# A change to a kernel

A Trainium2 kernel in Tile. Each change is traced through the code before it is run; then its result is given, and at the end why.

## The inputs

From the reference program:

~~~python
D_MODEL = 1024
BATCH = 1
SEQ = 512
DEPTH = 1
GRID_W = 64
CTX_LEN = 256
N_MIX_GROUPS = 4
D_GROUP = D_MODEL // N_MIX_GROUPS
D_MIX = N_MIX_GROUPS * D_GROUP
A_HEADS = 4
A_QK = 32
A_V = D_GROUP // A_HEADS
Q_BLOCK = 128
ROPE_BASE = 10000.0
B_HEADS = 4
B_DIM = D_GROUP // B_HEADS
WIN_R = 8
WIN_C = 16
POOL_SIZES = (2, 4, 8, 16)
POOL_CH = D_GROUP // len(POOL_SIZES)
HY_CH = D_GROUP
HY_ORDER = 2
HY_SHORT = 3
HY_BANDS = 16
HY_EMB = 1 + 2 * HY_BANDS
HY_HIDDEN = 64
HY_SIN_FREQ = 1.0
HY_MIN_DECAY = math.log(1e-2) / 1.5
HY_MAX_DECAY = math.log(1e-2) / 0.3
D_IN = 2 * A_HEADS * 2 * A_QK + A_HEADS * A_V + 3 * B_HEADS * B_DIM + D_GROUP + (HY_ORDER + 1) * HY_CH
N_EXPERTS = 16
N_EXPERT_GROUPS = 4
TOPK_GROUPS = 1
TOP_K = 2
D_EXPERT = 512
EPS = 1e-6
F32 = jnp.float32
ATTN_HEADS = 8
KV_HEADS = 2
Q_PER_KV = ATTN_HEADS // KV_HEADS
HEAD_DIM = 64
D_ATTN = ATTN_HEADS * HEAD_DIM
D_KV = KV_HEADS * HEAD_DIM
WINDOW = 128
BLOCK = 128
NUM_BUCKETS = 32
D_SSM = 512
def setup_inputs(seed=0):
    out = dict(first_inputs(seed))
    for name, value in second_inputs(seed + 1).items():
        if name != "x":
            out[name + "_2"] = value
    return out
def setup_inputs(seed=0):
    import zlib
    import numpy as np
    out = dict(_drawn_inputs(seed))
    spreads = {}
    factors = {'a_lambda': 8.0,
     'b_rpb': 8.0,
     'norm_gain_2': 8.0,
     'b_gate_2': 8.0,
     'attn_sink_2': 8.0,
     'rel_bias_table_2': 3.624,
     'ssm_a_re_2': 64.0,
     'ssm_a_im_2': 47.6,
     'ssm_log_dt_2': 49.744,
     'ssm_b_re_2': 64.0,
     'ssm_b_im_2': 64.0,
     'ssm_c_re_2': 64.0,
     'ssm_c_im_2': 64.0,
     'b_glu_2': 39.57}
    for name, (base, spread) in spreads.items():
        noise = np.random.default_rng([zlib.crc32(name.encode()), seed]).standard_normal(out[name].shape)
        drawn = base * np.exp(spread * noise) if base else spread * noise
        out[name] = jnp.asarray(drawn.astype(out[name].dtype))
    for name, factor in factors.items():
        out[name] = (out[name] * factor).astype(out[name].dtype)
    return out
~~~

## The kernel

This version passes the check below. Parts that the changes do not touch are left out, as marked.

~~~python
import math
from contextlib import ExitStack
import concourse.bass as bass
import concourse.tile as tile
from concourse import mybir
from concourse._compat import with_exitstack
F32 = mybir.dt.float32
F32R = mybir.dt.float32r
BF16 = mybir.dt.bfloat16
I32 = mybir.dt.int32
AF = mybir.ActivationFunctionType
ALU = mybir.AluOpType
AX = mybir.AxisListType
PSUM = bass.MemoryType.PSUM
DRAM = bass.MemoryType.DRAM
P = 128
S = 512
# ... lines 18 to 37 left out
def _host(i):
# ... lines 39 to 47 left out
    a["vec"] = np.concatenate(vec, axis=1)
# ... lines 49 to 59 left out
    a["hy_b"] = np.stack([f("hy_f_b1")[0], f("hy_f_b2")[0]], axis=1)
# ... lines 61 to 72 left out
    a["w_in_2"] = np.concatenate([w[:, 1280 + sp], w[:, 512:768], w[:, hp], w[:, 768 + hp], w[:, 1792 + sp],
                                  w[:, 2304:]], axis=1)
# ... lines 75 to 82 left out
def _split(x):
    import numpy as np
    x = np.asarray(x, np.float32)
    hi = (x.view(np.uint32) & np.uint32(0xFFFFF000)).view(np.float32)
    return hi, x - hi
def _consts():
# ... lines 89 to 100 left out
    ang = np.concatenate([(t // 64)[:, None] * inv, (t % 64)[:, None] * inv], axis=1)
# ... lines 102 to 127 left out
    lo, hi = math.log(1e-2) / 1.5, math.log(1e-2) / 0.3
    deltas = np.abs(np.linspace(lo, hi, 256))
# ... lines 130 to 134 left out
    for g, wd in enumerate((2, 4, 8, 16)):
# ... lines 136 to 147 left out
    a["wmask"] = np.tile(np.where(inw, 0.0, -1e30)[:, ::-1].astype(f4), (2, 1))
# ... lines 149 to 203 left out
def tile_model(ctx: ExitStack, tc: tile.TileContext, A, out):
    nc = tc.nc
    V, SC, G, SY, TE = nc.vector, nc.scalar, nc.gpsimd, nc.sync, nc.tensor
    root = ctx.enter_context(tc.tile_pool(name="root", bufs=1, reuse_waits="tile"))
    strm = ctx.enter_context(tc.tile_pool(name="strm", bufs=NRAW, reuse_waits="tile"))
    dram = ctx.enter_context(tc.tile_pool(name="dram", bufs=1, space=DRAM))
# ... lines 210 to 221 left out
        (eng or V).tensor_tensor(o, a, b, op=ALU.subtract)
    def add(o, a, b, eng=None):
        return (eng or V).tensor_tensor(o, a, b, op=ALU.add)
    def mul(o, a, b, eng=None):
        (eng or V).tensor_tensor(o, a, b, op=ALU.mult)
    def split(src, hi, lo):
        SC.copy(hi, src)
        sub(lo, src, hi.bitcast(F32))
    def mm3(ps, lh, ll, rh, rl, start, stop):
        TE.matmul(ps, lh, rh, start=start, stop=False)
        TE.matmul(ps, lh, rl, start=False, stop=False)
        TE.matmul(ps, ll, rh, start=False, stop=stop)
    wpool = []
    def raw_tile():
        return strm.tile([P, 2048], F32, tag="raw", name=nm("raw"), bufs=NRAW)
    def wpair(src, view):
        hi = wpool[-1].tile([P, 1024], F32R, tag="wh", name=nm("wh"))
        lo = wpool[-1].tile([P, 1024], F32R, tag="wl", name=nm("wl"))
        split(src, view(hi), view(lo))
        return view(hi), view(lo)
    def load_w(src, raw=None):
# ... lines 243 to 246 left out
        for h in range(2):
            hi, lo = wpair(raw[:, 1024 * h:1024 * h + 1024], lambda t: t)
            ws += [(hi[:, :512], lo[:, :512]), (hi[:, 512:], lo[:, 512:])]
        return ws
    def bf_stack(pool, src, rows, cols):
        st = pool.tile([P, cols], F32, name=nm("stk"))
# ... lines 253 to 269 left out
        raw = raw_tile()
# ... lines 271 to 274 left out
        raw = raw_tile()
# ... lines 276 to 285 left out
    big = ctx.enter_context(tc.tile_pool(name="big", bufs=1, reuse_waits="tile"))
    NB = 7
    bn = [0]
    def slot(dt, view=None, **kw):
        bn[0] += 1
        t = big.tile([P, 2048], dt, tag="r8", name=f"r8_{bn[0]}", bufs=NB)
        return t.rearrange(view, **kw) if view else t
    def nm(s="t"):
        bn[0] += 1
        return f"{s}{bn[0]}"
    ph1 = ExitStack()
    hh = [slot(F32R, "p (k t) -> p k t", k=4) for _ in range(2)]
    hl = [slot(F32R, "p (k t) -> p k t", k=4) for _ in range(2)]
# ... lines 299 to 304 left out
    def ada_mm(kc, ps, raw, row=None, alone=False):
# ... lines 306 to 309 left out
    def ada_end(b, ps, bias, pt=None):
        G.memset(bias, 0.0)
        for j in range(4):
            c = b * 2048 + 512 * j
            SY.dma_start(bias[32 * j:32 * j + 2], A["ada_b"][0:1, c:c + 512].partition_broadcast(2).rearrange("p o f -> p (o f)"))
        add(bias, bias, ps[:, :512])
        if b:
            for j in range(4):
                SY.dma_start(modd[b - 1][j:j + 1], bias[32 * j:32 * j + 1])
            return
        for i in range(4):
            TE.transpose(pt[:, P * i:P * i + P], bias[:, P * i:P * i + P], ident)
        v = pt[:, :512].rearrange("p (i a h r) -> p a h i r", i=4, a=2, h=2)
# ... lines 323 to 328 left out
    def chain(*gens):
        for g in gens:
            yield from g
    def take(gen, n=1):
        for _ in range(n):
            next(gen, None)
    def drain(gen):
        for _ in gen:
            pass
# ... lines 338 to 350 left out
    def nyq_mm(ps, altc, vh, vl, alone):
        for n, (tt, v) in enumerate(((0, vh), (0, vl), (1, vh), (1, vl))):
# ... lines 353 to 356 left out
    wp1 = ExitStack()
    wpool.append(wp1.enter_context(tc.tile_pool(name="wp1", bufs=3, side="right", reuse_waits="tile")))
    with tc.tile_pool(name="pz", bufs=8, space=PSUM, reuse_waits="tile") as pz, \
            tc.tile_pool(name="fl", bufs=1, side="right", reuse_waits="tile") as fl, \
            tc.tile_pool(name="nrm", bufs=1, reuse_waits="tile") as nrm:
# ... lines 362 to 377 left out
        def ada_load(kc):
            araw.append(tbl_tile(0, F32).rearrange("p a b -> p (a b)") if kc % 3 == 2 else raw_tile())
# ... lines 380 to 403 left out
        for layer, w in ((0, fw1), (1, fw2)):
# ... lines 405 to 407 left out
            SC.activation(f, ps[0:64], AF.Identity, bias=fb[:, layer:layer + 1])
# ... lines 409 to 428 left out
        for i in range(6):
            jk = hl[i % 2][:, 0:2].rearrange("p k t -> p (k t)")
            SC.activation(jk, toks[i], AF.Square, accum_out=rs[:, i:i + 1])
        V.tensor_scalar(rs, rs, 1.0 / D, EPS, op0=ALU.mult, op1=ALU.add)
        SC.activation(rs, rs, AF.Sqrt)
        V.reciprocal(rs, rs)
# ... lines 435 to 437 left out
        sqs = [fl.tile([P, 2, 256], F32, name=nm("sqs")) for _ in range(2)]
# ... lines 439 to 450 left out
        def norm_gen():
# ... lines 452 to 456 left out
            for k in range(KC):
                for src, n, hi, lo, ab in ((xs, 4, hh[k // 4][:, k % 4], hl[k // 4][:, k % 4], AB1),
                                           (cx, 2, hch[:, k], hcl[:, k], AB1c)):
                    pt = bank0()
                    for i in range(n):
                        TE.transpose(pt[:, P * i:P * i + P], src[:, i, P * k:P * k + P], ident)
                    w = n * P
                    SC.activation(hi, pt[:, :w], AF.Identity, bias=ab[:, 1, k:k + 1], scale=ab[:, 0, k:k + 1])
                    f = fl.tile([P, 512], F32, tag="sinf" if n == 4 else "sink", name=nm("hf"))
                    V.scalar_tensor_tensor(f[:, :w], pt[:, :w], ab[:, 0, k:k + 1], hi.bitcast(F32),
                                           op0=ALU.mult, op1=ALU.subtract)
                    if n == 4:
                        V.tensor_scalar(lo, f[:, :w], ab[:, 1, k:k + 1], None, op0=ALU.add)
                    else:
                        SC.activation(lo, f[:, :w], AF.Identity, bias=ab[:, 1, k:k + 1])
                yield
        side = norm_gen()
        def rel_rows():
# ... lines 475 to 478 left out
            G.memset(rel[96:97], -1e30)
# ... lines 480 to 487 left out
        def filt_norms():
# ... lines 489 to 493 left out
            SC.activation(hyn[:, 4], nps[:, :4], AF.Sqrt, bias=epst, scale=0.5)
            mul(hyn[:, 5], hyn[:, 4], vec[:, V_HS:V_HS + 4])
            V.reciprocal(hyn[:, 4], hyn[:, 4])
# ... lines 497 to 508 left out
        fold = [fl.tile([P, 2, 2, 256], F32, name=nm("fold")) for _ in range(2)]
        phs = []
        def fold_filter(part, o):
            hl_ = slot(F32R) if o else fl.tile([P, 2048], F32R, tag="ph", name=nm("ph"))
            ph, pl = hl_.rearrange("p (a s t c) -> a p s t c", a=2, s=2, t=2)
            g = fold[o]
            for tt in (1, 0):
                add(g[:, 0, tt], filt[:, tt, o, part], filt[:, tt + 2, o, part])
                sub(g[:, 1, tt], filt[:, tt, o, part], filt[:, tt + 2, o, part])
                split(g[:, :, tt], ph[:, :, tt], pl[:, :, tt])
            phs.append((ph, pl))
        def spectrum(n, part, o, f2):
            ph, pl = phs[n]
            c0 = o * 512 + part * 256
            ko = fl.tile([P, 2, 256], F32, tag="ko", name=nm("ko"), bufs=2)
            for j in range(2):
                if n or f2:
                    take(side)
                ps = bank0()[:, :256]
                dft_mm(ps, tbls[part], part, 2 * f2 + j, ph, pl, dfx)
                SC.copy(ko[:, j], ps)
            dst = kspec[2 * f2:2 * f2 + 2, :, c0:c0 + 256].rearrange("f p c -> p f c")
            if f2 == 0 and part == 0:
                V.tensor_scalar_mul(ko[0:1, 0], ko[0:1, 0], 0.5)
                ps = bank0()[0:2, :256]
                nyq_mm(ps, altc, ph, pl, True)
# ... lines 535 to 543 left out
        for n, (part, o) in enumerate(steps):
            for f2 in range(2):
                spectrum(n, part, o, f2)
                if f2 == 0 and n < 3:
                    fold_filter(*steps[n + 1])
            if n < 2:
                (filt_norms, rel_rows)[n]()
        for _ in side:
            pass
    hys = ExitStack()
    hyp = hys.enter_context(tc.tile_pool(name="hyp", bufs=1, reuse_waits="tile"))
    hyu = hyp.tile([P, 6, 514], F32, name="hyu")
    pool_u = hyp.tile([P, 2, 544], F32, name="pool_u")
    G.memset(pool_u, 0.0)
    G.memset(hyu, 0.0)
    bones = const("bones", [P, P])
# ... lines 560 to 573 stand in the diff
            hi = hs[k // 4][:, k % 4] if isinstance(hs, list) else hs[:, k]
            lo = ls[k // 4][:, k % 4] if isinstance(ls, list) else ls[:, k]
            mm3(ps[:, :n], wh[:, k], wl[:, k], hi, lo, k == 0, k == KC - 1)
    w_in = A["w_in"]
    def t512(s):
        return tmp.tile([P, S], F32, tag="t512", name=nm(s), bufs=2)
    def qk_proj(his, los, col_k, col_q, roped, qscale, bank):
        late = []
        def rotate(ps, hi, lo):
            xr = t512("rx")
            SC.copy(xr, ps)
            def rest():
                p2 = pacc()
                TE.matmul(p2, perm, xr, start=True, stop=True)
# ... lines 588 to 591 left out
                split(xr, hi, lo)
            late.append(rest)
        for col, c0, isk in ((col_k, 0, True), (col_q, 768, False)):
            w = fm_chunk(w_in, col)
            for m in range(2):
                hi, lo = his[m][:, c0:c0 + S], los[m][:, c0:c0 + S]
# ... lines 598 to 601 left out
                if roped:
                    rotate(ps, hi, lo)
                elif isk:
                    split(ps, hi, lo)
                else:
                    xr = t512("rx")
                    SC.mul(xr, ps, qscale)
                    split(xr, hi, lo)
                if isk:
                    pc = bank()
                    proj(w[m], hch, hcl, pc, C)
                    split(pc[:, :C], his[m][:, S:768], los[m][:, S:768])
                yield
        return late
    def qk_tile(pool=tmp):
        return pool.tile([P, 1280], F32R, tag="qk", name=nm("qk"), bufs=4)
    stacks = []
    def stack_heads(hi, lo):
        for r0 in range(0, P, 32):
            t = qk_tile(qap if len(stacks) > 3 else tmp)
            r = slice(r0, r0 + 32)
            G.dma_start(t[0:32], hi[r])
            for o, k, q in ((32, hi, lo), (64, lo, hi)):
                G.dma_start(t[o:o + 32, :768], k[r, :768])
# ... lines 626 to 649 stand in the diff
        def load():
            if len(raws) < len(todo):
                b, kc = todo[len(raws)]
                raws.append(slot(F32))
                SY.dma_start(raws[-1], A["ada_w"][kc * P:(kc + 1) * P, b * 2048:(b + 1) * 2048])
        load()
        load()
        acc = None
        for i, (b, kc) in enumerate(todo):
            yield
            ps = pacc()
            ada_mm(0, ps, raws[i], kc, True)
            if kc == 0:
# ... lines 663 to 668 left out
    def ada_bias(b):
        bias = qap.tile([P, S], F32, tag="ab", name=nm("ab"))
        G.memset(bias, 0.0)
        for j in range(4):
            c = b * 2048 + 512 * j
            SY.dma_start(bias[32 * j:32 * j + 1], A["ada_b"][0:1, c:c + 512])
        return bias
    vt = tmp.tile([P, 6, 512], F32, name="vt")
    rps = ExitStack()
    with rps:
        rpool = rps.enter_context(tc.tile_pool(name="rp", bufs=1, reuse_waits="tile"))
# ... lines 680 to 683 left out
        qa = [[rpool.tile([P, 1280], F32R, name=nm("qa")) for _ in range(2)] for _ in range(2)]
        def qk_a():
            last = yield from qk_proj(*qa, 256, 0, True, 1.0, phalf)
# ... lines 687 to 689 left out
        take(qka, 5)
        stack = chain(*(stack_heads(hi, lo) for hi, lo in zip(*qa)))
        def v_proj(col, c0):
# ... lines 693 to 695 left out
            for h in range(2):
                hi, lo = wpair(raw[:, 1024 * h:1024 * h + 1024], lambda t: t)
                vw += [(hi[:, 256 * k:256 * k + 256], lo[:, 256 * k:256 * k + 256]) for k in range(4)]
# ... lines 699 to 709 left out
        for i, _ in enumerate(v_proj(512, 0)):
            if i == 0:
                drain(qka)
            take(stack, 1)
        for _ in v_proj(1280, 256):
            take(stack, 1)
    def hy_proj():
        for ch in range(4):
            w = fm_chunk(w_in, 1536 + 256 * ch)
            for m in range(2):
                ps = pacc()
                proj(w[m], hh, hl, ps, S)
                if ch == 0:
                    SC.copy(pool_u[:, m, 16:528], ps)
                else:
                    SC.copy(hyu[:, 2 * (ch - 1) + m, 1:513], ps)
                yield
# ... lines 727 to 730 left out
    lam = root.tile([P, 4], F32, name="lam")
# ... lines 732 to 734 left out
    V.tensor_reduce(lam[:, 0:2], lp, axis=AX.X, op=ALU.add)
    SC.activation(lam[:, 0:2], lam[:, 0:2], AF.Exp)
    sub(lam[:, 2:3], lam[:, 1:2], lam[:, 0:1])
    V.tensor_scalar_add(lam[:, 3:4], lam[:, 2:3], -LAM_INIT)
    subg = root.tile([P, 1], F32, name="subg")
    V.tensor_scalar_mul(subg, vec[:, V_SUB:V_SUB + 1], 1.0 - LAM_INIT)
    scale_a = 32.0 ** -0.5
    def transpose_p(ap_, p):
        at = ap_.tile([P, 6, P], F32, tag="at", name=nm("at"), bufs=4)
        for a, n in ((0, 4), (4, 2)):
            pt = pacc()
            for k in range(n):
                TE.transpose(pt[:, k * P:k * P + P], p[:, (a + k) * P:(a + k) * P + P], ident)
            SC.copy(at[:, a:a + n].rearrange("p k q -> p (k q)"), pt[:, :n * P])
        return at
    def attn_out(pair, qt, ats, col0, o):
        po = pacc()
        for kt in range(6):
            for j in range(2):
                TE.matmul(po[64 * j:64 * j + 64, :P], vt[:, kt, col0 + (2 * pair + j) * 64:][:, :64],
                          ats[j][:, kt], start=(kt == 0), stop=(kt == 5))
        V.tensor_copy(o[:, qt * P:qt * P + P], po[:, :P])
    wmask = tmp.tile([P, 64], F32, name="wmask")
    SY.dma_start(wmask, A["wmask"])
    qb = []
    def qk_b():
        qb.extend([qk_tile() for _ in range(2)] for _ in range(2))
        yield from qk_proj(*qb, 1024, 768, False, 0.125, pacc)
    def norm_a(pair, o):
        sq = t512("sqA")
        mul(sq, o, o)
        p2 = pacc()
        TE.matmul(p2, bones, sq, start=True, stop=True)
        SC.activation(sq, p2, AF.Sqrt, bias=epst)
# ... lines 769 to 809 stand in the diff
                SY.dma_start(T2[t][64 * hf:64 * hf + 64, h, hf:15 + hf],
                             bass.AP(tensor=rpd.tensor, offset=rpd.offset + (2 * t + h) * 15 * P,
                                     ap=[[1, 64], [P, 15], [1, 64]]))
        for r, a, b in ((slice(0, P), 1, 15), (slice(0, 64), 0, 1), (slice(64, P), 15, 16)):
# ... lines 814 to 819 stand in the diff
        SY.dma_start(icnt, A["icnt"])
        wbd = plp.tile([P, 2, P], F32, name="wbd")
        G.memset(wbd, 0.0)
        for g in range(4):
            r = (g % 2) * 64
            SY.dma_start(wbd[r:r + 64, g // 2, r:r + 64], A["pool_w"][g])
        pw = plp.tile([P, 2, 544], F32, name="pw")
        for m in range(2):
            u = pool_u[:, m]
            a, b = pw[:, 0], pw[:, 1]
            add(a[:, 1:544], u[:, 0:543], u[:, 1:544], eng=G)
            lo = 0 if m else 64
            add(b[lo:P, 2:543], a[lo:P, 1:542], a[lo:P, 3:544], eng=G)
# ... lines 833 to 840 left out
            ps = pacc()
# ... lines 842 to 847 left out
    tbp = tbs.enter_context(tc.tile_pool(name="tbf", bufs=1, side="right", reuse_waits="tile"))
    tb = [tbp.tile([P, 2, 2, S], F32R, name=nm("tb")) for _ in range(2)]
    itb = [tbp.tile([P, 2, 4, 258], F32R, name=nm("itb")) for _ in range(2)]
# ... lines 851 to 862 left out
    def fold_split(vf, pt, m):
        for b in range(4):
            TE.transpose(pt[:, b * P:b * P + P], vf[:, b // 2, b % 2 * P:b % 2 * P + P], ident)
        cs = slice(m * P, m * P + P)
        split(pt.rearrange("p (s t c) -> p s t c", s=2, t=2), vth[:, :, :, cs], vtl[:, :, :, cs])
    def conv_gen():
        for i in (4, 5, 0, 1, 2, 3):
            d = x2[:, i - 2] if i in (2, 3) else plp.tile([P, S], F32, tag="cv", name=nm("cv"), bufs=2)
# ... lines 871 to 878 left out
                    V.scalar_tensor_tensor(o_, hyu[:, i, 2 + lo_:2 + hi_:st_], c[2], d[:, lo_:hi_:st_],
                                           op0=ALU.mult, op1=ALU.add)
            else:
                V.scalar_tensor_tensor(d, hyu[:, i, 2:514], c[2], d, op0=ALU.mult, op1=ALU.add)
            if i > 3:
                vf = plp.tile([P, 2, 256], F32, tag="cv", name=nm("vf"), bufs=2)
                for sg, op in ((0, ALU.add), (1, ALU.subtract)):
                    V.tensor_tensor(vf[:, sg, 1:], d[:, 1:256], d[:, 511:256:-1], op=op)
                    V.tensor_tensor(vf[:, sg, 0:1], d[:, 0:1], d[:, 256:257], op=op)
                fold_split(vf, pacc(), i - 4)
            yield
    mix_slot(1)
    def norm_gen(o):
# ... lines 892 to 927 stand in the diff
    mo = ExitStack()
    wpool.append(mo.enter_context(tc.tile_pool(name="wp2", bufs=4, reuse_waits="tile")))
    gg = slot(F32, "p (a d) -> p a d", a=2)
    g1b, g2b = gg[:, 0], gg[:, 1]
    mod_row(g1b, 2)
    mod_row(g2b, 5)
    pps = ExitStack()
    pph = pps.enter_context(tc.tile_pool(name="pph", bufs=4, space=PSUM, reuse_waits="tile"))
    def pacc(tag="acc"):
        return pph.tile([P, 512], F32, tag=tag, name=nm("ps"))
    with tc.tile_pool(name="hy", bufs=1, reuse_waits="tile") as hy:
        yh = hy.tile([P, 4, 512], F32R, name="yh")
        yl = hy.tile([P, 4, 512], F32R, name="yl")
        for o in range(2):
            for fc in range(4):
                kt = hy.tile([P, 2, 256], F32, tag="kt", name=nm("kt"), bufs=2)
                SY.dma_start(kt, kspec[fc][:, o * 512:o * 512 + 512].rearrange("p (a c) -> p a c", a=2))
                ps = pacc("acc")
# ... lines 946 to 960 left out
            for m in range(2):
                sym, asy = pacc("acc")[:, :258], pacc("acc")[:, :256]
# ... lines 963 to 980 left out
                if o == 0:
# ... lines 982 to 985 left out
                    fold_split(zf, pacc("acc"), m)
# ... lines 987 to 991 left out
    tbs.close()
    h2d = dram.tile([S, D], F32, name="h2d")
    ml = mo.enter_context(tc.tile_pool(name="ml", bufs=1, reuse_waits="tile"))
# ... lines 995 to 1002 left out
    grow = [ml.tile([P, D], F32, name=nm("grow")) for _ in range(3)]
# ... lines 1004 to 1011 left out
    xrp = exs.enter_context(tc.tile_pool(name="xr", bufs=3, reuse_waits="tile"))
    rt = ExitStack()
    rp = rt.enter_context(tc.tile_pool(name="rt", bufs=1, reuse_waits="tile"))
    def r16(n, shape=(4, 16), dt=F32):
        return rp.tile([P, *shape], dt, name=nm(n))
    x1t = [slot(F32, "p (a d) -> p a d", a=2) for _ in range(2)]
# ... lines 1018 to 1026 left out
    V.scalar_tensor_tensor(A2b, A2b, 1.0, n2b, op0=ALU.add, op1=ALU.mult)
# ... lines 1028 to 1041 left out
    ps = pacc()
# ... lines 1043 to 1057 left out
    def out_end(ps, tt, ns):
# ... lines 1059 to 1061 left out
        SC.activation(ps, x1[tt][:, ns], AF.Square, accum_out=ss[:, n, tt:tt + 1])
    def flip(tt, n, xT, eng):
        ps = pacc()
# ... lines 1065 to 1080 left out
        raw = mk("raw")
        SY.dma_start(raw.rearrange("p (k n) -> p k n", k=4), src[rows, cols].rearrange("(k p) n -> p k n", p=P))
        return raw
    def pair_mm(ps, lh, raws, first, last):
        for k in range(4):
            for i, raw in enumerate(raws):
                c = slice(64 * i, 64 * i + 64)
                TE.matmul(ps[c], lh[:, k, c], raw[:, k * 512:k * 512 + 512], start=first and k == 0, stop=last and k == 3)
    def wload(name, e, rows, cols, mk):
        raw = wraw(name, e, rows, cols, mk)
        ws = []
        for h in range(2):
            hi, lo = mk("wh"), mk("wl")
            split(raw[:, 1024 * h:1024 * h + 1024], hi, lo)
            ws += [(hi[:, :512], lo[:, :512]), (hi[:, 512:], lo[:, 512:])]
# ... lines 1096 to 1100 left out
        add(h, h, B2b, eng=G)
        G.dma_start(h2d[tt * P:(tt + 1) * P, :], h)
    n0, n1 = slice(0, 512), slice(512, 1024)
    pss = [pacc("w") for _ in range(4)]
    for half in range(2):
        w = w_out(half, n0)
        for tt in range(4):
            out_mm(pss[tt], w, half, tt)
    for tt in range(4):
        out_end(pss[tt], tt, n0)
    wh2 = [w_out(half, n1) for half in range(2)]
    pre = [[wraw("moe_w1", i, slice(0, 512), slice(0, 512), mk0) for i in range(2)]]
    lgn, lgT = pacc(), pacc()
    nl, ee, sco, sel = (r16(n) for n in ("nl", "ee", "sco", "sel"))
    nm_, sm = r16("nm", (4,)), r16("sm", (4,))
    for pair in range(2):
        pss = [pacc("w") for _ in range(2)]
        xTs = [rp.tile([P, KC, P], F32, tag="xT", name=nm("xT"), bufs=2) for _ in range(2)]
        for t in range(2):
            flip(2 * pair + t, 0, xTs[t], SC.copy)
        order = [(0, 0), (1, 0), (0, 1), (1, 1)] if pair == 0 else [(0, 0), (0, 1), (1, 0), (1, 1)]
        for t, half in order:
            tt = 2 * pair + t
            out_mm(pss[t], wh2[half], half, tt)
# ... lines 1125 to 1127 left out
            out_end(pss[t], tt, n1)
            add(r1[:, c], ss[:, 0, c], ss[:, 1, c])
            root2 = SC.activation(r1[:, c], r1[:, c], AF.Sqrt, scale=1.0 / D, bias=epst)
            V.reciprocal(r1[:, c], r1[:, c])
# ... lines 1132 to 1139 left out
            V.tensor_reduce(nm_[:, c], nl[:, tt], axis=AX.X, op=ALU.min)
# ... lines 1141 to 1145 left out
    ph1.close()
    iota = misc[:, 128:256]
    for tt in range(4):
        c = slice(tt, tt + 1)
        with tc.issue_after(root2.ins):
            hold_a = SC.activation(ee[:, tt], nl[:, tt], AF.Exp, scale=-1.0, bias=nm_[:, c], accum_out=sm[:, c])
        V.reciprocal(sm[:, c], sm[:, c])
        V.scalar_tensor_tensor(sel[:, tt], ee[:, tt], sm[:, c], rowsb[:, 0:16], op0=ALU.mult, op1=ALU.add)
    with tc.issue_after(hold_a.ins):
        SC.activation(h3, h3, AF.Identity, scale=r1[:, 3:4])
    add(h3, h3, B2b, eng=G)
# ... lines 1157 to 1164 left out
    V.reduce_max(gs.rearrange("p t g -> p (t g)"), pb, axis=AX.X)
    gm, g1h = r16("gm", (4,)), r16("g1h", (4, 4))
    b4 = lambda t: t.unsqueeze(2).to_broadcast([P, 4, 4])
    V.reduce_max(gm, gs, axis=AX.X)
    V.tensor_tensor(g1h, gs, b4(gm), op=ALU.is_ge)
    mul(g1h, g1h, misc[:, 16:20].unsqueeze(1).to_broadcast([P, 4, 4]))
    V.reduce_max(gm, g1h, axis=AX.X)
    V.tensor_tensor(g1h, g1h, b4(gm), op=ALU.is_equal)
    bt4 = [P, 16, 4, 4]
    Ar = rp.tile([P, 16, 4, 4], F32, tag="sq", name="Ar")
    V.tensor_tensor(Ar, s4.unsqueeze(2).to_broadcast(bt4), s4.unsqueeze(3).to_broadcast(bt4), op=ALU.is_ge)
    mul(Ar, Ar, misc[:, 100:116].rearrange("p (a b) -> p a b", a=4).unsqueeze(1).to_broadcast(bt4))
    ra, rb = r16("ra", (16, 4)), r16("rb", (16, 4))
    V.reduce_sum(ra, Ar, axis=AX.X)
    V.reduce_sum(rb, Ar.rearrange("p t a b -> p t b a"), axis=AX.X)
# ... lines 1180 to 1190 left out
    pos = pacc()
# ... lines 1192 to 1197 left out
    def pick(row, out=None, n="pk", dt=F32):
        pr = r16("pr", (2, 4, 16))
        mul(pr, M, row)
        o = r16(n, (8,), dt)
        V.reduce_sum(o.rearrange("p (t k) -> p k t", k=2), pr, axis=AX.X)
# ... lines 1203 to 1210 left out
    V.tensor_tensor(Ls0, im.unsqueeze(1).unsqueeze(1).to_broadcast(b64), v0.unsqueeze(3).to_broadcast(b64), op=ALU.is_equal)
    sps_ = pacc()
# ... lines 1213 to 1222 left out
    V.tensor_tensor(cmp, key.unsqueeze(1).to_broadcast(b16), key.unsqueeze(2).to_broadcast(b16), op=ALU.is_gt)
    V.reduce_sum(rr[:, 0], cmp, axis=AX.X)
    V.tensor_scalar_add(rr[:, 1], rr[:, 0], 1.0)
    hu, ht = r16("hu", (2, 16)), r16("ht", (2, 16))
    V.scalar_tensor_tensor(ht, rr, 2.5, rr, op0=ALU.is_gt, op1=ALU.mult)
    add(ht, ht, rr)
    V.scalar_tensor_tensor(hu, rr, 8.0, ht, op0=ALU.add, op1=ALU.min)
# ... lines 1230 to 1233 left out
    V.tensor_single_scalar(ex, key, 0.5, op=ALU.is_gt)
    for lim in (128.5, 256.5, 384.5):
        V.scalar_tensor_tensor(ex, key, lim, ex, op0=ALU.is_gt, op1=ALU.add)
# ... lines 1237 to 1242 left out
    V.tensor_tensor(over, p4, b416(cap), op=ALU.is_ge)
# ... lines 1244 to 1263 left out
    tps = pacc()
# ... lines 1265 to 1269 left out
    with tc.issue_after(hold_v.ins):
        for tt in range(4):
            SC.activation(sco[:, tt], ee[:, tt], AF.Identity, scale=sm[:, tt:tt + 1])
# ... lines 1273 to 1275 left out
        V.reciprocal(ws, ws)
# ... lines 1277 to 1295 left out
        V.reduce_sum(ef[:, 0:NOV], eo, axis=AX.X)
        V.tensor_scalar_min(ef[:, 0:NOV], ef[:, 0:NOV], 15.0)
        V.tensor_copy(ef[:, NOV:NOV + 1], cum[0:1, 15:16])
        V.reduce_sum(ef[:, NOV + 1:], er, axis=AX.X)
        V.tensor_copy(ovr, ef)
    rt.close()
    pps.close()
    pq = mo.enter_context(tc.tile_pool(name="pq", bufs=8, space=PSUM, reuse_waits="tile"))
    def bank():
        return pq.tile([P, 512], F32, tag="b", name=nm("pb"))
    ex_ = exs.enter_context(tc.tile_pool(name="ex", bufs=2, reuse_waits="tile"))
# ... lines 1307 to 1322 left out
    def expert_ops(cols, e, held=None):
        two = isinstance(e, tuple)
        def mk(tag):
# ... lines 1326 to 1330 left out
            if len(have[0]) < n:
                have[0].append(make())
# ... lines 1333 to 1337 left out
        for gc in cols:
            g = grow[grown[0] % 3]
            grown[0] += 1
            G.indirect_dma_start(g[:], None, h2d[:], bass.IndirectOffsetOnAxis(ap=tT[:, gc:gc + 1] if gc else tS, axis=0),
                                 bounds_check=S - 1, oob_is_err=False)
            rows.append(g)
        yield
        gs = []
        for g in rows:
# ... lines 1347 to 1356 left out
            gs.append((gh, gl))
        yield
        hps = [[mk("bank"), mk("bank")] for _ in ts]
# ... lines 1360 to 1374 left out
        for t in ts:
# ... lines 1376 to 1378 left out
            hss.append(hs)
        yield
        tps = []
        for t in ts:
# ... lines 1383 to 1390 left out
            tps.append((th, tl))
        yield
        ys = [(mk("yh"), mk("yl")) for _ in ts]
# ... lines 1394 to 1408 left out
        for t in ts:
            ohs.append(mk("oh"))
            V.tensor_scalar(ohs[t], i512, tf[:, cols[t]:cols[t] + 1], None, op0=ALU.is_equal)
        for n in range(2):
            ns = slice(n * 512, n * 512 + 512)
            for tt in range(4):
                ps = mk("bank")
                for t in ts:
                    for i, y in enumerate(ys[t]):
# ... lines 1418 to 1429 left out
    for o in "LDSDSDSSSD":
        plan.append(large if o == "L" else (single if o == "S" else double).pop(0))
# ... lines 1432 to 1435 left out
    next(gens[0])
    next(gens[0])
    for e in range(NG):
        more = e + 1 < NG
        if more:
            next(gens[e + 1])
        if more and e and e != MID:
            next(gens[e + 1])
        if not more:
            drain(gens[e - 2])
            next(gens[e - 1])
            next(gens[e - 1])
        if e == 0:
            with tc.issue_after(hold_a.ins), tc.issue_after(hold_v.ins):
                next(gens[0])
# ... lines 1451 to 1453 left out
            V.reduce_sum(gsl_, gps[:, :3 * NTL].rearrange("p (c n) -> p n c", c=3), axis=AX.X)
            next(gens[1])
        else:
            next(gens[e])
        if e > 1:
            drain(gens[e - 2] if more else gens[e - 1])
        if e and more:
            next(gens[e - 1])
        next(gens[e])
        if e == MID:
            next(gens[e + 1])
        if e and more:
            next(gens[e - 1])
    drain(gens[NG - 1])
    rest = nc.values_load(ovr[0:1, NOV:NOV + 1], min_val=0, max_val=NOV)
    with tc.If(rest > 0):
        held = {}
        for j in range(NOV):
            drain(expert_ops([NU + j], expert_id(j), held))
    exs.close()
    fg2 = slot(F32)[:, :D]
    mul(fg2, fgb, fgb, eng=G)
    b2 = ctx.enter_context(tc.tile_pool(name="b2", bufs=1, side="right", reuse_waits="tile"))
    wp3 = ctx.enter_context(tc.tile_pool(name="wp3", bufs=3, side="right", reuse_waits="tile"))
    x1d = dram.tile([4, P, D], F32, name="x1d")
    with tc.tile_pool(name="n2", bufs=1, reuse_waits="tile") as n2:
        s1, rc = (n2.tile([P, 4], F32, name=nm("s")) for _ in range(2))
        s1h, s2h = (n2.tile([P, 2, 4], F32, name=nm("s")) for _ in range(2))
        SC.activation(rc[:, 0:1], epst, AF.Sqrt)
        hps = [bank() for _ in range(8)]
        for tt in range(4):
            c = slice(tt, tt + 1)
            for n in range(2):
                ns = slice(n * 512, n * 512 + 512)
                sq = n2.tile([P, 512], F32, tag="sq", name=nm("sq"), bufs=6)
                SC.activation(sq, x1[tt][:, ns], AF.Square, accum_out=s1h[:, n, c])
                V.tensor_tensor_reduce(sq, sq, fg2[:, ns], scale=1.0, scalar=0.0, op0=ALU.mult, op1=ALU.add,
                                       accum_out=s2h[:, n, c])
# ... lines 1492 to 1495 left out
            V.reciprocal(rc[:, c], rc[:, c])
# ... lines 1497 to 1500 left out
        hth = [slot(F32R, "p (k t) -> p k t", k=4) for _ in range(2)]
        htl = [slot(F32R, "p (k t) -> p k t", k=4) for _ in range(2)]
        for k in range(KC):
            g = gg[:, k:k + 1]
            hi, lo = hth[k // 4][:, k % 4], htl[k // 4][:, k % 4]
# ... lines 1506 to 1534 left out
    pb = ctx.enter_context(tc.tile_pool(name="pb", bufs=6, space=PSUM, reuse_waits="tile"))
# ... lines 1536 to 1539 left out
    att = b2.tile([P, 4, S], F32, name="att2")
# ... lines 1541 to 1582 left out
    gq = gqs.enter_context(tc.tile_pool(name="gq", bufs=1, side="right", reuse_waits="tile"))
# ... lines 1584 to 1612 left out
    for ch in range(2):
        w = fm_chunk(w2, 768 + 256 * ch)
        for m in range(2):
# ... lines 1616 to 1620 left out
            qs = [q2s[i][:, 2 * ch + m] for i in range(2)]
# ... lines 1622 to 1625 left out
    sp0 = sp0s.enter_context(tc.tile_pool(name="sp0", bufs=1, reuse_waits="tile"))
    def tt_(o, a, b, op, eng=None):
        (eng or V).tensor_tensor(o, a, b, op=op)
    def frac(t, k):
        V.tensor_scalar(k, t, MAGIC, None, op0=ALU.add)
        V.tensor_scalar(k, k, MAGIC, None, op0=ALU.subtract)
# ... lines 1632 to 1634 left out
        SC.activation(s_out, t, AF.Sin, scale=6.283185)
        V.tensor_single_scalar(k, t, 0.25, op=ALU.is_gt)
        V.scalar_tensor_tensor(t, t, 0.25, k, op0=ALU.add, op1=ALU.subtract)
        SC.activation(c_out, t, AF.Sin, scale=6.283185)
# ... lines 1639 to 1643 left out
    a8, r8 = (sp0.tile([P, 32], F32, name=nm("a8")) for _ in range(2))
    pw = [sp0.tile([P, 2, 32, 8], F32, name=nm("pw")) for _ in range(2)]
    with tc.tile_pool(name="spt", bufs=1, reuse_waits="tile") as spt:
        def st(n, shape, dt=F32, **kw):
# ... lines 1648 to 1650 left out
        are, aim = pa[:, 0], pa[:, 1]
# ... lines 1652 to 1668 left out
        V.tensor_scalar(r8, rho, 8.0, None, op0=ALU.mult)
        frac(r8, k_)
        SC.activation(a8, x_, AF.Exp, scale=8.0)
# ... lines 1672 to 1674 left out
        SC.activation(e1, e1, AF.Tanh, scale=0.5)
# ... lines 1676 to 1684 left out
        V.tensor_scalar(e1, e1, 2.0, None, op0=ALU.mult)
# ... lines 1686 to 1688 left out
        V.tensor_single_scalar(mf, mf, 1.0, op=ALU.is_lt)
# ... lines 1690 to 1696 left out
        V.tensor_scalar(t_, rho, 0.5, None, op0=ALU.mult)
        frac(t_, k_)
        SC.activation(hs_, t_, AF.Sin, scale=6.283185)
# ... lines 1700 to 1732 left out
    def gq_scores(n, hp):
# ... lines 1734 to 1739 left out
        for a in range(2):
            pss = [bank2(), bank2()]
# ... lines 1742 to 1746 left out
            for kv in range(2):
                V.tensor_tensor_reduce(W[:, kv, a, :nk], pss[kv][:, :nk], T5[:, kv * 4 + h4, ::-1][:, off:off + nk],
                                       scale=1.0, scalar=-1e30, op0=ALU.add, op1=ALU.max,
                                       accum_out=sm[:, 0, 2 * kv + a:2 * kv + a + 1])
# ... lines 1751 to 1755 left out
        for kv in range(2):
            for a in range(2):
                i = 2 * kv + a
                SC.activation(W[:, kv, a, :nk], W[:, kv, a, :nk], AF.Exp, bias=sm[:, 0, i:i + 1],
                              accum_out=sm[:, 2, i:i + 1])
# ... lines 1761 to 1802 left out
    ssm_in(0, G, Gt, tts.enter_context(tc.tile_pool(name="tt0", bufs=1, reuse_waits="tile")).tile([P, 8, 8, 16], F32, name="Tt0"))
# ... lines 1804 to 1813 left out
    sp = sps.enter_context(tc.tile_pool(name="sp", bufs=1, reuse_waits="tile"))
    def st(n, shape, dt=F32, **kw):
# ... lines 1816 to 1840 left out
        for d, lo, n in ((0, 7, 8), (1, 0, 7)):
# ... lines 1842 to 1873 left out
    def ssm_scan(bps, tabs):
# ... lines 1875 to 1894 left out
        X = zi
# ... lines 1896 to 1952 left out
    for q in range(4):
# ... lines 1954 to 1959 left out
        X = ssm_scan(bps, tabs)
# ... lines 1961 to 1976 left out
    b3 = ctx.enter_context(tc.tile_pool(name="b3", bufs=1, reuse_waits="tile"))
    xr = b3.tile([P, 4, D], F32, name="xr")
    SY.dma_start(xr, x1d.rearrange("t p d -> p t d"))
    gl = ctx.enter_context(tc.tile_pool(name="gl", bufs=1, reuse_waits="tile"))
# ... lines 1981 to 1984 left out
    pss = [bank2() for _ in range(4)]
# ... lines 1986 to 1991 left out
        SC.activation(sg, pss[m], AF.Sigmoid, bias=vec[:, V_BGLU + m:V_BGLU + m + 1])
# ... lines 1993 to 1995 left out
        mul(s2_, s2_, zs[m], eng=G)
# ... lines 1997 to 2004 left out
    for n in range(2):
        ns = slice(n * 512, n * 512 + 512)
        pss = [bank2() for _ in range(4)]
# ... lines 2008 to 2047 left out
~~~

## The check

Each version is built for the chip and then run in the instruction-level simulator with its race detector on. The run must end, and the outputs must be finite and agree with the reference within bounds. A version can fail by a data race, a semaphore race, a deadlock, NaN or inf, wrong values, a read of memory that it has not written, or a refusal by the build. The simulator fills memory that was never written with NaN and refuses most reads of bytes that still belong to an earlier tile. Tile gives a tile its slot at its first write; tiles of one tag take their slots in the order in which the code first writes them, while other ready work may be reordered; a deadlock over slots is found when the kernel is built. The race detector takes semaphore waits and drains, with what follows from them, as order. Queue order serves between TensorE's matmuls and transposes, except in the row-tile case below; on another engine it does not order a compute instruction's write after an earlier compute instruction's read, whatever the distance. It also counts as data races, when nothing orders them, two engines on one PSUM bank and 32-partition quadrant, reads included; two matmuls from different row tiles of one tiling mode into one bank and quadrant; and two Pool instructions in which different Q7 cores both read or both write the same 16 partitions, the cores being counted from each operand's start partition. A wait on an engine's compute instruction covers its earlier compute instructions. Most reads of SBUF or PSUM bytes last written under another tensor's name are refused, padding included.

## Change 1, to the kernel above

~~~diff
--- before.py
+++ after.py
@@ -560,14 +560,16 @@
     tms = ExitStack()
     tmp = tms.enter_context(tc.tile_pool(name="tmp", bufs=1, reuse_waits="tile"))
     qas = ExitStack()
-    qap = qas.enter_context(tc.tile_pool(name="qa", bufs=1, reuse_waits="tile"))
+    qap = qas.enter_context(tc.tile_pool(name="qa", bufs=1, side="right", reuse_waits="tile"))
     pp = tms.enter_context(tc.tile_pool(name="pp", bufs=2, space=PSUM, reuse_waits="tile"))
     def pacc():
         return pp.tile([P, 512], F32, tag="o", name=nm("ps"))
-    def pwide():
-        return pp.tile([P, 1024], F32, tag="S", name=nm("psw"), bufs=3)
+    def ppair():
+        return pp.tile([P, 1536], F32, tag="S", name=nm("psw"))
+    halves = [0]
     def phalf():
-        return pwide()[:, :S]
+        halves[0] += 1
+        return ppair()[:, :S] if halves[0] % 2 else pacc()
     def proj(w, hs, ls, ps, n):
         wh, wl = w
         for k in range(KC):
@@ -626,24 +628,27 @@
                 G.dma_start(t[o:o + 32, 768:], q[r, 768:])
             stacks.append(t)
             yield
+    HALVES = (((0, 512), (512, 768)), ((0, 256), (256, 768)))
     def scores_a(pair, j, qt):
-        pss = [pwide(), pwide()]
+        pt = ppair()
         for c in range(2):
             t = stacks[4 * pair + 2 * j + c]
-            for a, b in ((0, 512), (512, 768)):
-                TE.matmul(pss[c][:, a:b], t[:96, 768 + qt * P:768 + qt * P + P], t[:96, a:b], start=True, stop=True)
-        return pss
+            for a, b in HALVES[c]:
+                TE.matmul(pt[:, 768 * c + a:768 * c + b], t[:96, 768 + qt * P:768 + qt * P + P], t[:96, a:b],
+                          start=True, stop=True)
+        return pt.rearrange("p (c k) -> p c k", c=2)
     def scores_b(his, los, pair, qt):
         hi, lo = his[pair], los[pair]
         qs = slice(768 + qt * P, 768 + qt * P + P)
-        pss = [pwide(), pwide()]
-        for a, b in ((0, 512), (512, 768)):
+        pt = ppair()
+        for h in range(2):
             for n in range(3):
                 for i in range(2):
                     r = slice(64 * i, 64 * i + 64)
-                    TE.matmul(pss[i][:, a:b], (lo if n == 2 else hi)[r, qs], (lo if n == 1 else hi)[r, a:b],
-                              start=(n == 0), stop=(n == 2))
-        return pss
+                    a, b = HALVES[i][h ^ i]
+                    TE.matmul(pt[:, 768 * i + a:768 * i + b], (lo if n == 2 else hi)[r, qs],
+                              (lo if n == 1 else hi)[r, a:b], start=(n == 0), stop=(n == 2))
+        return pt.rearrange("p (c k) -> p c k", c=2)
     def ada_gen():
         todo = [(b, kc) for b in (1, 2) for kc in range(KC)]
         raws = []
@@ -769,41 +774,47 @@
         V.reciprocal(sq, sq)
         V.scalar_tensor_tensor(o, o, subg, sq, op0=ALU.mult, op1=ALU.mult)
         split(o, mixh[0][:, pair], mixl[0][:, pair])
-    side = chain(hy_proj(), qk_b())
+    side = chain(qk_b(), hy_proj())
     ada = ada_gen()
     mix_slot(0)
-    with tc.tile_pool(name="att", bufs=2, reuse_waits="tile") as ap_:
-        for pair in range(2):
-            o = tmp.tile([P, S], F32, tag="oA", name=nm("oA"), bufs=2)
-            for qt in range(4):
-                ats = []
-                for j in range(2):
-                    st = ap_.tile([P, 8], F32, tag="st", name=nm("stA"), bufs=4)
-                    pss = scores_a(pair, j, qt)
-                    pr = ap_.tile([P, 2, 768], F32, tag="p", name=nm("pA"))
-                    for c in range(2):
-                        V.reduce_max(st[:, c:c + 1], pss[c][:, :768], axis=AX.X)
-                        V.tensor_scalar_mul(st[:, 2 + c:3 + c], st[:, c:c + 1], -scale_a)
-                        SC.activation(pr[:, c], pss[c][:, :768], AF.Exp, bias=st[:, 2 + c:3 + c],
-                                      scale=scale_a, accum_out=st[:, 4 + c:5 + c])
-                    V.reciprocal(st[:, 6:8], st[:, 4:6])
-                    mul(st[:, 7:8], st[:, 7:8], lam[:, 3:4])
-                    V.tensor_scalar_mul(pr[:, 1], pr[:, 1], st[:, 7:8])
-                    V.scalar_tensor_tensor(pr[:, 0], pr[:, 0], st[:, 6:7], pr[:, 1], op0=ALU.mult, op1=ALU.add)
-                    ats.append(transpose_p(ap_, pr[:, 0]))
-                    take(side, 1)
-                    take(ada, 1)
-                attn_out(pair, qt, ats, 0, o)
-            if pair == 0:
-                norm_a(0, o)
-    for _ in side:
-        pass
-    for _ in ada:
-        pass
-    wp1.close()
+    ap_ = tms.enter_context(tc.tile_pool(name="att", bufs=2, reuse_waits="tile"))
+    def soft_a(pss):
+        st = ap_.tile([P, 16], F32, tag="st", name=nm("stA"), bufs=4)
+        pr = ap_.tile([P, 2, 768], F32, tag="p", name=nm("pA"))
+        V.reduce_max(st[:, 0:2], pss, axis=AX.X)
+        V.tensor_scalar_mul(st[:, 2:4], st[:, 0:2], -scale_a)
+        for c in range(2):
+            SC.activation(pr[:, c], pss[:, c], AF.Exp, bias=st[:, 2 + c:3 + c],
+                          scale=scale_a, accum_out=st[:, 4 + c:5 + c])
+        V.reciprocal(st[:, 6:8], st[:, 4:6])
+        mul(st[:, 7:8], st[:, 7:8], lam[:, 3:4])
+        V.tensor_scalar_mul(pr[:, 1], pr[:, 1], st[:, 7:8])
+        V.scalar_tensor_tensor(pr[:, 0], pr[:, 0], st[:, 6:7], pr[:, 1], op0=ALU.mult, op1=ALU.add)
+        return pr[:, 0]
+    units_a = [(pair, qt, j) for pair in range(2) for qt in range(4) for j in range(2)]
+    units_b = [(pair, qt) for pair in range(2) for qt in range(4)]
+    pss = scores_a(0, 0, 0)
+    oA, ats = [], []
+    for n, (pair, qt, j) in enumerate(units_a):
+        pr = soft_a(pss)
+        if n == 0:
+            oA = [tmp.tile([P, S], F32, tag="oA", name=nm("oA"), bufs=2) for _ in range(2)]
+            take(side, 1)
+        pss = scores_a(*(units_a[n + 1][i] for i in (0, 2, 1))) if n < 15 else scores_b(*qb, *units_b[0])
+        take(side, n in (0, 2, 4, 6, 8, 10, 11, 12, 14))
+        take(ada, 1 if n < 13 else 0)
+        if n in (4, 8, 12):
+            take(ada, 1)
+        ats.append(transpose_p(ap_, pr))
+        if j:
+            attn_out(pair, qt, ats, 0, oA[pair])
+            ats = []
+        if n == 9:
+            norm_a(0, oA[0])
+    drain(ada)
+    o = oA[1]
     qas.close()
     T2 = [slot(F32, "p (h d k) -> p h d k", h=2, d=16) for _ in range(2)]
-    plp = tms.enter_context(tc.tile_pool(name="pl", bufs=1, reuse_waits="tile"))
     for t in range(2):
         for h in range(2):
             for hf in range(2):
@@ -814,6 +825,10 @@
             for h in range(2):
                 d = T2[t][r, h, a:b]
                 add(d, d, wmask[r].unsqueeze(1).to_broadcast([r.stop - r.start, b - a, 64]), eng=G)
+    take(side, 1)
+    drain(side)
+    wp1.close()
+    plp = tms.enter_context(tc.tile_pool(name="pl", bufs=1, reuse_waits="tile"))
     def pool_gen():
         mix_slot(2)
         icnt = plp.tile([P, 2, S], F32, name="icnt")
@@ -892,36 +907,40 @@
         norm_a(1, o)
         yield
     side = chain(pool_gen(), norm_gen(o), conv_gen())
-    with tc.tile_pool(name="att", bufs=2, reuse_waits="tile") as ap_:
-        for pair in range(2):
+    def soft_b(pss, pair, qt):
+        st = ap_.tile([P, 16], F32, tag="st", name=nm("stB"), bufs=4)
+        pc = ap_.tile([P, 2, 768], F32, tag="p", name=nm("pB"))
+        v3 = lambda t: t.rearrange("p (d k) -> p d k", k=64)
+        for j in range(2):
+            V.tensor_tensor_reduce(v3(pc[:, j, :S]), v3(pss[:, j, :S]),
+                                   T2[pair][:, j, 7 - 2 * qt:15 - 2 * qt, ::-1], scale=1.0, scalar=-1e30,
+                                   op0=ALU.add, op1=ALU.max, accum_out=st[:, j:j + 1])
+        V.reduce_max(st[:, 2:4], pss[:, :, S:], axis=AX.X)
+        for j in range(2):
+            V.tensor_scalar(st[:, 4 + j:5 + j], st[:, j:j + 1], st[:, 2 + j:3 + j], -1.0,
+                            op0=ALU.max, op1=ALU.mult)
+            SC.activation(pc[:, j, S:], pss[:, j, S:], AF.Exp, bias=st[:, 4 + j:5 + j],
+                          accum_out=st[:, 8 + j:9 + j])
+            SC.activation(pc[:, j, :S], pc[:, j, :S], AF.Exp, bias=st[:, 4 + j:5 + j],
+                          accum_out=st[:, 6 + j:7 + j])
+        add(st[:, 6:8], st[:, 6:8], st[:, 8:10])
+        V.reciprocal(st[:, 10:12], st[:, 6:8])
+        for j in range(2):
+            V.tensor_scalar_mul(pc[:, j], pc[:, j], st[:, 10 + j:11 + j])
+        return pc
+    for n, (pair, qt) in enumerate(units_b):
+        if qt == 0:
             o = t512("oB")
-            for qt in range(4):
-                ats = []
-                st = ap_.tile([P, 16], F32, tag="st", name=nm("stB"), bufs=4)
-                pss = scores_b(*qb, pair, qt)
-                pc = ap_.tile([P, 2, 768], F32, tag="p", name=nm("pB"))
-                v3 = lambda t: t.rearrange("p (d k) -> p d k", k=64)
-                for j in range(2):
-                    V.tensor_tensor_reduce(v3(pc[:, j, :S]), v3(pss[j][:, :S]),
-                                           T2[pair][:, j, 7 - 2 * qt:15 - 2 * qt, ::-1], scale=1.0, scalar=-1e30,
-                                           op0=ALU.add, op1=ALU.max, accum_out=st[:, j:j + 1])
-                    V.reduce_max(st[:, 2 + j:3 + j], pss[j][:, S:768], axis=AX.X)
-                    V.tensor_scalar(st[:, 4 + j:5 + j], st[:, j:j + 1], st[:, 2 + j:3 + j], -1.0,
-                                    op0=ALU.max, op1=ALU.mult)
-                    SC.activation(pc[:, j, S:], pss[j][:, S:768], AF.Exp, bias=st[:, 4 + j:5 + j],
-                                  accum_out=st[:, 8 + j:9 + j])
-                    SC.activation(pc[:, j, :S], pc[:, j, :S], AF.Exp, bias=st[:, 4 + j:5 + j],
-                                  accum_out=st[:, 6 + j:7 + j])
-                add(st[:, 6:8], st[:, 6:8], st[:, 8:10])
-                V.reciprocal(st[:, 10:12], st[:, 6:8])
-                for j in range(2):
-                    V.tensor_scalar_mul(pc[:, j], pc[:, j], st[:, 10 + j:11 + j])
-                    ats.append(transpose_p(ap_, pc[:, j]))
-                take(side, 1)
-                attn_out(pair, qt, ats, 256, o)
+        pc = soft_b(pss, pair, qt)
+        if n < 7:
+            pss = scores_b(*qb, *units_b[n + 1])
+        take(side, 1)
+        ats = [transpose_p(ap_, pc[:, j]) for j in range(2)]
+        take(side, 1)
+        attn_out(pair, qt, ats, 256, o)
+        if qt == 3:
             split(o, mixh[1][:, pair], mixl[1][:, pair])
-    for _ in side:
-        pass
+    drain(side)
     tms.close()
     hys.close()
     mix_slot(3)
~~~

### Trace

1. The hunks in order.
 - Hunk 1: pool `qa` moves to `side="right"`. `pwide` ([P,1024], tag "S", `bufs=3`) becomes `ppair` ([P,1536], tag "S", pool default `bufs=2`). `phalf` alternates `ppair` and `pacc`.
 - Hunk 2: `scores_a` and `scores_b` each write their two 768-column score blocks into one 1536-column tile, with `HALVES` choosing the column pieces.
 - Hunk 3: `side` becomes `chain(qk_b(), hy_proj())`. The A loop is pipelined over `units_a`, with new positions for `take(side)` and `take(ada)`; `att` lives in `tms`; the first `scores_b` is issued at n=15.
 - Hunk 4: `drain(side)`, `wp1.close()` and the opening of `plp` move after the T2 block.
 - Hunk 5: the B loop is pipelined through `soft_b` over `units_b`.

2. PSUM size. A `ppair` tile is 1536 × 4 = 6144 bytes, which is three 2 KiB banks; two slots take six banks. Tag "o" has two slots of one bank each. The sum is 8 banks, and the Trainium skill's PSUM page gives 8 banks per partition. This fits exactly.

3. Pool order. `wp1` sits on the right and is opened before `qa`, which now sits above it on the right. `qas.close()` comes before `wp1.close()`, so the right side closes in stack order. On the left, `att` and then `plp` are entered in `tms` above `tmp`. `qk_b` and `hy_proj`, which use `fm_chunk`, are drained before `wp1.close()`. No fault of order shows here.

4. `scores_a` pieces. For c=0 the columns are 0–512 (bank 0) and 512–768 (bank 1). For c=1 they are 768+0 to 768+256 = 768–1024 (bank 1) and 1024–1536 (bank 2). No matmul crosses a bank. Each is a single `start=True, stop=True` matmul from partition 0 (`t[:96]`), so nothing accumulates and one row position is used. The second `start` in bank 1 clears bits, not data. This closes.

5. `scores_b` pieces, with h^i worked out.
 - h=0: i=0 takes `HALVES[0][0]`, columns 0–512, bank 0. i=1 takes `HALVES[1][1]`, columns 1024–1536, bank 2.
 - h=1: i=0 takes `HALVES[0][1]`, columns 512–768, bank 1. i=1 takes `HALVES[1][0]`, columns 768–1024, also bank 1.
 So at h=1 the loop over n interleaves two open groups in one bank, on all four quadrants. i=0 reads partitions 0–63 and i=1 reads 64–127, which are different row tiles. The PSUM page says different row tiles may not access one bank at the same time, and queue order does not serve across them. Further, i=1's `start=(n == 0)` clears the bits of i=0's group, so i=0's n=1 product overwrites its n=0 product instead of adding. This is a fault in a run: a bank conflict, with wrong sums behind it. Whether a run is reached at all depends on the steps below.

6. Who holds the "qk" slots? `qk_tile` uses tag "qk" with `bufs=4` in `tmp`. `stack_heads` calls `qk_tile(qap if len(stacks) > 3 else tmp)`: stacks 0–3 go to `tmp` and stacks 4–7 to `qa`. `scores_a` reads `stacks[4 * pair + 2 * j + c]`, so stacks 0–3 are exactly pair 0's. All four `tmp` slots are therefore held until pair 0 ends. Stacks 0 and 1 are last read by unit (0,3,0), index 6; stacks 2 and 3 by unit (0,3,1), index 7.

7. When are the `qb` tiles first written? `qk_b` makes four `qk_tile()` with the default pool `tmp`, the same tag. In the old code `side` began with `hy_proj`, whose shown yields number 4 × 2 = 8, and pair 0 made 8 takes. So `qk_b` started with pair 1, once stacks 0–3 had had their last reads in code order. In the new code `qk_b` is first in the chain, and n=0 makes `take(side, 1)` twice: once under `if n == 0`, once because 0 is in the tuple. Both fall before `transpose_p` of unit 0.

8. What those two trips issue. `qk_b` passes `roped=False` and `bank=pacc`. The first column is `(col_k, 0, True)`, so m=0 runs `split(ps, hi, lo)`, then `pc = bank()`, `proj(...)`, `split(pc[:, :C], his[m][:, S:768], los[m][:, S:768])`. The second trip does the same for m=1. The allocation of `ps` is in left-out lines, but `pc` alone is enough: two `pc` tiles of tag "o" are written, one per trip. Each is released only after `split` has written `his[m]` and `los[m]`, and those tiles need "qk" slots still held by stacks 0–3.

9. Could reordering let the rest proceed? The `qb` writes wait for units 6 and 7 of `scores_a` on TensorE, which do not themselves depend on `qb`. The scheduler may move other ready work, so the chain of units has to be followed.
 - Tag "o" has two slots, and its tiles are first written in code order. Both `pc` tiles come before the `pt` of unit 0's `transpose_p`, and neither can be released. At most those tiles stand in the two slots, so unit 0's transposes never get a slot.
 - `pr` has tag "p" and two slots. Unit 0's `pr` is read by its transposes, so it is not released. Unit 1 takes the second slot. Unit 2's `pr`, first written by `SC.activation(pr[:, c], ...)`, has no slot.
 - Unit 2's `pss` is then never fully read. Tag "S" has two slots: units 0 and 1 release theirs, and units 2 and 3 take them. Unit 4's scores need unit 2's slot, so they wait, and units 6 and 7 lie behind.

10. The cycle is therefore: `qb` slot → last reads of stacks 0–3 at units 6 and 7 → "S" slot → unit 2's softmax → "p" slot → unit 0's transposes → "o" slot → `split` of `pc` → `qb` slot. No link is optional, and moving ready work does not break it, since each waiting instruction lacks a slot and each tag keeps its code order.

11. Remaining places. `scores_b(*qb, *units_b[0])` at n=15 follows ten takes, of which `qk_b` uses four, so by code order its operands would have been written. In `soft_b`, st columns 0–11 are each written before they are read. In `soft_a`, `V.reduce_max(st[:, 0:2], pss, axis=AX.X)` takes one PSUM input of shape [P,2,768] and is legal by the access rules. Neither place brings an earlier fault.

12. Weighing. Two faults stand: the slot cycle of step 10, and the shared bank 1 of step 5 with its row-tile conflict and lost partial product. The cycle is certain on every schedule and is found when the kernel is built, before any matmul runs, so it is met first. The forecast is a deadlock caused by starting `qk_b` while pair 0's stacks still hold all four "qk" slots.

Verdict before the run: it deadlocks (chance of passing: 2 in 100).

### Result

The version deadlocked.

~~~text
DeadlockException: Deadlock detected!
Tile ab290_1986 (needed by I-1987, InstMemset from kernel.py::676) is waiting for a slot of tag 'ab' of pool 'qa' (bufs=1); all of that tag's slots are held by ab211_1544.
Tile r8_203_1511 (needed by I-1512, InstDMACopy from kernel.py::659) is waiting for a slot of tag 'r8' of pool 'big' (bufs=7); all of that tag's slots are held by r8_1_83, r8_202_1509, r8_2_84, r8_3_85, r8_4_86, r8_5_87, r8_6_88.
Tile qk188_1382 (needed by I-1421, InstTensorCopy from kernel.py::228) is waiting for a slot of tag 'qk' of pool 'tmp' (bufs=4); all of that tag's slots are held by qk158_1005, qk160_1037, qk162_1069, qk164_1101.
Tile ps200_1455 (needed by I-1456, InstMatmult from kernel.py::231) is waiting for a slot of tag 'o' of pool 'pp' (bufs=2); all of that tag's slots are held by ps197_1396, ps198_1423.
Tile wh266_1835 (needed by I-1837, InstTensorCopy from kernel.py::228) is waiting for a slot of tag 'wh' of pool 'wp1' (bufs=3); all of that tag's slots are held by wh195_1392, wh221_1595, wh223_1599.
Tile raw335_2230 (needed by I-2231, InstDMACopy from kernel.py::277) is waiting for a slot of tag 'raw' of pool 'strm' (bufs=2); all of that tag's slots are held by raw265_1833, raw311_2086.
Tile psw234_1661 (needed by I-1662, InstMatmult from kernel.py::637) is waiting for a slot of tag 'S' of pool 'pp' (bufs=2); all of that tag's slots are held by psw209_1534, psw219_1588.
Tile pA218_1579 (needed by I-1582, InstActivation from kernel.py::787) is waiting for a slot of tag 'p' of pool 'att' (bufs=2); all of that tag's slots are held by pA185_1371, pA208_1525.
If the tiles on a line above must be live at the same time, raise bufs= for their tag or give some of them another tag.
  line 2063, in kernel: with _tile.TileContext(nc) as tc:
~~~

## Trying a fix

Steps 6 to 10 found it: "qk188_1382" waits behind qk158, qk160, qk162 and qk164; held ps197 and ps198 block ps200, and pA185 and pA208 block pA218. The chain starting with `qk_b()` sets it off. Step 5's bank sharing also needs mending.

~~~diff
--- before.py
+++ after.py
@@ -641,13 +641,12 @@
         hi, lo = his[pair], los[pair]
         qs = slice(768 + qt * P, 768 + qt * P + P)
-        pt = ppair()
-        for h in range(2):
+        pts = [ppair(), ppair()]
+        for a, b in HALVES[0]:
             for n in range(3):
                 for i in range(2):
                     r = slice(64 * i, 64 * i + 64)
-                    a, b = HALVES[i][h ^ i]
-                    TE.matmul(pt[:, 768 * i + a:768 * i + b], (lo if n == 2 else hi)[r, qs],
+                    TE.matmul(pts[i][:, a:b], (lo if n == 2 else hi)[r, qs],
                               (lo if n == 1 else hi)[r, a:b], start=(n == 0), stop=(n == 2))
-        return pt.rearrange("p (c k) -> p c k", c=2)
+        return pts
     def ada_gen():
         todo = [(b, kc) for b in (1, 2) for kc in range(KC)]
@@ -775,5 +774,12 @@
         V.scalar_tensor_tensor(o, o, subg, sq, op0=ALU.mult, op1=ALU.mult)
         split(o, mixh[0][:, pair], mixl[0][:, pair])
-    side = chain(qk_b(), hy_proj())
+    def side_a():
+        hy = hy_proj()
+        for _ in range(4):
+            next(hy)
+            yield
+        yield from qk_b()
+        yield from hy
+    side = side_a()
     ada = ada_gen()
     mix_slot(0)
@@ -913,12 +919,12 @@
         v3 = lambda t: t.rearrange("p (d k) -> p d k", k=64)
         for j in range(2):
-            V.tensor_tensor_reduce(v3(pc[:, j, :S]), v3(pss[:, j, :S]),
+            V.tensor_tensor_reduce(v3(pc[:, j, :S]), v3(pss[j][:, :S]),
                                    T2[pair][:, j, 7 - 2 * qt:15 - 2 * qt, ::-1], scale=1.0, scalar=-1e30,
                                    op0=ALU.add, op1=ALU.max, accum_out=st[:, j:j + 1])
-        V.reduce_max(st[:, 2:4], pss[:, :, S:], axis=AX.X)
         for j in range(2):
+            V.reduce_max(st[:, 2 + j:3 + j], pss[j][:, S:768], axis=AX.X)
             V.tensor_scalar(st[:, 4 + j:5 + j], st[:, j:j + 1], st[:, 2 + j:3 + j], -1.0,
                             op0=ALU.max, op1=ALU.mult)
-            SC.activation(pc[:, j, S:], pss[:, j, S:], AF.Exp, bias=st[:, 4 + j:5 + j],
+            SC.activation(pc[:, j, S:], pss[j][:, S:768], AF.Exp, bias=st[:, 4 + j:5 + j],
                           accum_out=st[:, 8 + j:9 + j])
             SC.activation(pc[:, j, :S], pc[:, j, :S], AF.Exp, bias=st[:, 4 + j:5 + j],
~~~

Four takes precede n=6, so `qk_b` starts there, after unit 7's scores have read stacks 2 and 3; its four steps end at n=11, before `scores_b` at n=15. The B heads get separate "S" tiles, hence no shared bank; both slots are free once the preceding softmax has read them. PSUM stays at eight banks. Pool space and the left-out "r8" uses are the remaining risk, since T2 now precedes the last reads of `hh`. Chance of passing: 77 in 100.

The patched version passed the check.

The run confirms the whole patch: the build found a slot for every tile and the check passed; the patched version was not run on a chip. Moving `qk_b` cures the slot cycle. The separate "S" tiles in `scores_b` answer step 5, but no run tested either part alone. Given up are the packed B pair and its spare "S" slot, so the next B scores wait for `soft_b`'s reads, and `qk_b` as the first side work.

## Why change 1 failed

A tag's tiles are first written in code order and a held slot is not reused; this comes from the stated check and the message. A tile may therefore wait only on readers whose own slots do not depend on it. Before the change, the eight shown `hy_proj` steps filled pair 0's eight takes, so `qk_b` began only when all reads of stacks 0–3 stood earlier in the code.

On a chip. The build stops while the instructions are being ordered, so no program exists and nothing reaches a chip.

The trace in hindsight. Steps 6 to 10 decided it, and the message confirms the "qk", "o", "p" and "S" links.

Steps 8 and 9 are off only in which tiles hold the two "o" slots: they name one `pc` per trip. The split that needs `qk188_1382` is I-1421, between the tiles numbered 1396 and 1423, which leaves room for one projection of 24 matmuls. So `ps197_1396` and `ps198_1423` are most likely the `ps` and `pc` of the first trip, and `ps200_1455` belongs to the second; the cycle is the same.

Step 5's second fault, two open groups from different row tiles in bank 1, was never reached by a run. The patched version lacks it, since `pts` gives each head its own banks.

To carry over. When a generator is moved earlier in an interleaved loop, check for each tag it allocates which later units still read the tiles holding those slots, and whether its unfinished work keeps slots, in PSUM or SBUF, that those units need.
